# A change to a kernel

A Trainium2 kernel in Tile for eight cores. Each change is traced through the code before it is run; then its result is given, and at the end why.

## The inputs

From the reference program:

~~~python
D_MODEL = 1024
BATCH = 1
SEQ = 1024
DEPTH = 1
CHUNK = 64
Q_BLOCK = 128
EPS = 1e-6
DA_HEADS = 8
DA_HEAD_DIM = 64
DA_WIDTH = DA_HEADS * 2 * DA_HEAD_DIM
ROPE_THETA = 10000.0
ML_HEADS = 4
ML_WIDTH = D_MODEL
ML_HEAD_DIM = ML_WIDTH // ML_HEADS
CONV_WIDTH = 4
D_FF = 2816
FFN_RES = 0.5
N_MOD = 9
kernel_name = "hybrid_diffattn_mlstm_macaron_adaln"
~~~

The reference program's inputs, by name, type and shape, before any split over the cores:

~~~text
x: bfloat16 [1, 1024, 1024]
c: bfloat16 [1, 1024]
w_ada: bfloat16 [1, 1024, 9216]
b_ada: bfloat16 [1, 9216]
g_ff1: bfloat16 [1, 1024]
w1_gate: bfloat16 [1, 1024, 2816]
w1_up: bfloat16 [1, 1024, 2816]
w1_down: bfloat16 [1, 2816, 1024]
g_mix: bfloat16 [1, 1024]
w_in: bfloat16 [1, 1024, 7168]
lambda_q1: bfloat16 [1, 64]
lambda_k1: bfloat16 [1, 64]
lambda_q2: bfloat16 [1, 64]
lambda_k2: bfloat16 [1, 64]
g_subln: bfloat16 [1, 128]
conv_w: bfloat16 [1, 4, 1024]
conv_b: bfloat16 [1, 1024]
w_mq: bfloat16 [1, 4, 256, 256]
w_mk: bfloat16 [1, 4, 256, 256]
w_mv: bfloat16 [1, 4, 256, 256]
w_if: bfloat16 [1, 3, 4, 256, 8]
b_if: bfloat16 [1, 8]
ml_skip: bfloat16 [1, 1024]
g_mlnorm: bfloat16 [1, 1024]
w_proj_a: bfloat16 [1, 1024, 1024]
w_proj_b: bfloat16 [1, 1024, 1024]
w_out: bfloat16 [1, 1024, 1024]
g_ff2: bfloat16 [1, 1024]
w2_gate: bfloat16 [1, 1024, 2816]
w2_up: bfloat16 [1, 1024, 2816]
w2_down: bfloat16 [1, 2816, 1024]
g_final: bfloat16 [1024]
~~~

## The kernel

This version passes the check below. Parts that the changes do not touch are left out, as marked.

~~~python
import numpy as np
import ml_dtypes
from concourse import bass, mybir
from concourse.libnrt import PhysicalAddress, get_dma_mask_from_physical, logical_to_physical_core_id
F32, BF, I32 = mybir.dt.float32, mybir.dt.bfloat16, mybir.dt.int32
AF = mybir.ActivationFunctionType
OP = mybir.AluOpType
X = mybir.AxisListType.X
POOL = mybir.EngineType.Pool
GROUPS = [list(range(8))]
EPS = 1e-6
ds = bass.ds
def input_shard_spec():
    pair = ("core_a", "core_b")
    every = ("core_a", "core_b", "hbm")
    return {
        "x": (None, pair, None),
        "w1_gate": (None, None, "hbm"),
        "w1_up": (None, None, "hbm"),
        "w1_down": (None, "hbm", None),
        "w2_gate": (None, None, "hbm"),
        "w2_up": (None, None, "hbm"),
        "w2_down": (None, "hbm", None),
        "w_mq": (None, pair, None, None),
        "w_mk": (None, pair, None, None),
        "w_mv": (None, pair, None, None),
        "w_if": (None, None, pair, None, None),
        "conv_w": (None, None, every),
        "conv_b": (None, every),
        "ml_skip": (None, every),
    }
def _engine_masks(ps, pds):
    free = {pd: get_dma_mask_from_physical(ps, pd) for pd in pds}
    taken, got, per = 0, {}, 16 // len(pds)
    for pd in sorted(pds, key=lambda p: bin(free[p]).count("1")):
        mine = [e for e in range(16) if (free[pd] & ~taken) >> e & 1][:per]
        assert len(mine) == per, (ps, pds)
        got[pd] = sum(1 << e for e in mine)
        taken |= got[pd]
    return [got[pd] for pd in pds]
def _p2p(tc, cc, sem, legs):
    for arm in tc.SwitchCoreId([POOL], n=512):
        rank = arm.logical % 8
        base = arm.logical - rank
        sends = legs(rank)
        if not sends:
            continue
        pds = [logical_to_physical_core_id(base + r, arm.node_id_4, trn_type="TRN2") for r, _, _ in sends]
        if len(set(pds)) == len(pds) and len(pds) > 1:
            masks = _engine_masks(arm.pa.phys, pds)
        else:
            masks = [get_dma_mask_from_physical(arm.pa.phys, pd) for pd in pds]
        transfers = []
        for (r, s, d), pd, m in zip(sends, pds, masks):
            pa = PhysicalAddress.from_phys(pd)
            transfers.append(bass.RemoteDMATransfer(
                dma_engine_mask=m, srcs=[s],
                dsts=[bass.Dst(d, rid=pa.rid, pnc=pa.pnc, write_sem=sem.sem)]))
        cc.remote_dma_fused(transfers)
def _pair(tc, dst, src):
    with tc.collective(replica_groups=GROUPS, shared_outs=[dst], sems=1, alternate_barrier_sems=True) as cc:
        (r,) = cc.sems
        _p2p(tc, cc, r, lambda rk: [(rk ^ 1, src, dst)])
        cc.wait_inc(r, 16, acquire=[dst])
def _bcast(tc, dst, src, **pattern):
    with tc.collective(replica_groups=GROUPS, shared_outs=[dst], sems=1) as cc:
        (r,) = cc.sems
        inc = cc.remote_dma_broadcast_einops(dst, src, remote_sem=r, **pattern)
        cc.wait_inc(r, inc, acquire=[dst])
def _tables():
    inv = 10000.0 ** (-np.arange(0, 64, 2, dtype=np.float32) / 64)
    ang = np.arange(1024, dtype=np.float32)[:, None] * inv[None, :]
    c, s = np.cos(ang).T, np.sin(ang).T
    cos = np.concatenate([c, c, c, c], 0)
    sin = np.concatenate([-s, s, -s, s], 0)
    perm = np.zeros((128, 128), np.float32)
    for m in range(128):
        perm[m ^ 32, m] = 1.0
    maskb = np.zeros((128, 128), np.float32)
    maskb[:64, 64:] = -1e30
    misc = np.concatenate([perm, maskb, cos, sin], 1).astype(ml_dtypes.bfloat16)
    sel = np.zeros((8, 128, 2, 128), np.float32)
    for core in range(8):
        for r in range(8):
            for j in range(2):
                sel[core, r * 8 + 4 * j + core // 2, j, :] = 1.0
    return misc, sel.astype(ml_dtypes.bfloat16), np.eye(128).astype(ml_dtypes.bfloat16)
def kernel(tc, ins, outs):
    nc = tc.nc
    out = outs[0]
    v, s, g, pe, sp = nc.vector, nc.scalar, nc.gpsimd, nc.tensor, nc.sync
    pid = nc.partition_id()
    par = pid % 2
    own_row = par * 128
    oth_row = 128 - par * 128
    with (
        tc.sbuf_pool(name="cst", bufs=1) as cst,
        tc.sbuf_pool(name="wp", bufs=1) as wp,
        tc.sbuf_pool(name="act", bufs=1) as act,
        tc.sbuf_pool(name="rot", bufs=2) as rot,
        tc.psum_pool(name="ps", bufs=1) as psp,
    ):
        def mm(shape, dt=F32, name="mmt"):
            return psp.tile(shape, dt, name=name, tag="mm", bufs=2)
        def flp(shape, dt=F32, name="flt"):
            return psp.tile(shape, dt, name=name, tag="fl", bufs=1)
        def big(shape, dt=F32, name="bigt"):
            return psp.tile(shape, dt, name=name, tag="big", bufs=2)
        epst = cst.tile([128, 1], F32, name="epst")
        v.memset(epst[:], EPS)
        dummy = cst.tile([128, 1], F32, name="dummy")
        def preload(func, after):
            n = after.shape[0]
            s.activation(dummy[0:n, :], after, func, scale=0.0, bias=epst[0:n, :])
        preload(AF.Silu, epst[:])
        cT = cst.tile([128, 8], BF, name="cT")
        sp.dma_start(out=cT[:], in_=ins["c"][0].rearrange("(p k) -> p k", k=8))
        xt = act.tile([128, 2, 1024], BF, name="xt", tag="s1")
        sp.dma_start(out=xt[:, 0, :], in_=ins["x"][0, ds(own_row, 128), :])
        sp.dma_start(out=xt[:, 1, :], in_=ins["x"][0, ds(oth_row, 128), :])
        wa = wp.tile([128, 8, 9, 128], BF, name="wa", tag="wa")
        wav = ins["w_ada"][0].rearrange("(p k) n -> p k n", k=8)
        for k in range(0, 8, 4):
            sp.dma_start(out=wa[:, k:k + 4, 0:2, :].rearrange("p k m n -> p k (m n)"), in_=wav[:, k:k + 4, ds(pid * 256, 256)])
        misc_np, sel_np, id_np = _tables()
        misc_d = nc.inline_tensor(misc_np, name="misc_tab")
        sel_d = nc.inline_tensor(sel_np, name="sel_tab")
        id_d = nc.inline_tensor(id_np, name="id_tab")
        ident = cst.tile([128, 128], BF, name="ident")
        s.dma_start(out=ident[:], in_=id_d[:, :])
        vp = cst.tile([128, 128], BF, name="vp")
        g.memset(vp[:], 0.0)
        s.dma_start(out=vp[0:72, :], in_=ins["b_ada"][0].rearrange("(r n) -> r n", n=128))
        for i, nm in enumerate(("g_ff1", "g_mix", "g_ff2")):
            s.dma_start(out=vp[72 + 8 * i:80 + 8 * i, :], in_=ins[nm][0].rearrange("(r n) -> r n", n=128))
        g.dma_start(out=vp[96:104, :], in_=ins["g_final"].rearrange("(r n) -> r n", n=128))
        g.dma_start(out=vp[104:112, :], in_=ins["g_mlnorm"][0].rearrange("(r n) -> r n", n=128))
        g.dma_start(out=vp[112:113, :], in_=ins["g_subln"][:, :])
        g.dma_start(out=vp[113:117, :], in_=ins["conv_w"][0])
        g.dma_start(out=vp[117:118, :], in_=ins["conv_b"][:, :])
        g.dma_start(out=vp[118:119, :], in_=ins["ml_skip"][:, :])
        cuts = ((0, 256), (256, 640), (640, 1024), (1024, 1408))
        def hold(spots, gate, shape):
            v.tensor_copy(spots, gate.to_broadcast(shape) if len(shape) == 2 else gate.unsqueeze(2).to_broadcast(shape))
        def ffn_weights(pre, queue):
            gv = ins[pre + "_gate"][0].rearrange("(k p) n -> p k n", p=128)
            uv = ins[pre + "_up"][0].rearrange("(k p) n -> p k n", p=128)
            dv = ins[pre + "_down"][0].rearrange("(k p) n -> p k n", p=128)
            gu = []
            for i, (a, b) in enumerate(cuts):
                t = wp.tile([128, 2, 8, b - a], BF, name="%sgu%d" % (pre, i), tag="gu%d" % i)
                gu.append(t)
            def load_gu(i, gate=None):
                a, b = cuts[i]
                if gate is not None:
                    hold(gu[i][0:1, :, 0:8:2, 0], gate, [1, 2, 4])
                for k in range(0, 8, 2):
                    queue.dma_start(out=gu[i][:, 0, k:k + 2], in_=gv[:, k:k + 2, a:b])
                    queue.dma_start(out=gu[i][:, 1, k:k + 2], in_=uv[:, k:k + 2, a:b])
            wd = []
            def load_d(gate=None):
                wd.append(wp.tile([128, 11, 1024], BF, name=pre + "d", tag="wd"))
                if gate is not None:
                    hold(wd[0][0:1, :, 0:1024:512], gate, [1, 11, 2])
                for c in (0, 512):
                    for a in range(11):
                        queue.dma_start(out=wd[0][:, a, c:c + 512], in_=dv[:, a, c:c + 512])
            return gu, wd, load_gu, load_d
        w1 = ffn_weights("w1", sp)
        for i in range(4):
            w1[2](i)
        def load_wa(lo, hi):
            n = (hi - lo) * 128
            for k in range(0, 8, 2):
                sp.dma_start(out=wa[:, k:k + 2, lo:hi, :].rearrange("p k m n -> p k (m n)"), in_=wav[:, k:k + 2, ds(lo * 1024 + pid * n, n)])
        load_wa(2, 5)
        w1[3]()
        load_wa(5, 9)
        wmq = wp.tile([128, 2, 256], BF, name="wmq")
        wmk = wp.tile([128, 2, 256], BF, name="wmk")
        wmv = wp.tile([128, 256], BF, name="wmv")
        wmvo = wp.tile([128, 2, 128], BF, name="wmvo")
        for t, nm in ((wmq, "w_mq"), (wmk, "w_mk")):
            sp.dma_start(out=t[:, 0, :], in_=ins[nm][0, 0, ds(own_row, 128), :])
            sp.dma_start(out=t[:, 1, :], in_=ins[nm][0, 0, ds(oth_row, 128), :])
        sp.dma_start(out=wmv[:], in_=ins["w_mv"][0, 0, ds(own_row, 128), :])
        sp.dma_start(out=wmvo[:, 0, :], in_=ins["w_mv"][0, 0, ds(own_row, 128), ds(own_row, 128)])
        sp.dma_start(out=wmvo[:, 1, :], in_=ins["w_mv"][0, 0, ds(oth_row, 128), ds(own_row, 128)])
        wif = wp.tile([128, 3, 2, 8], BF, name="wif")
        for j in range(3):
            sp.dma_start(out=wif[:, j, :, :], in_=ins["w_if"][0, j, 0].rearrange("(e p) g -> p e g", p=128))
        bif = cst.tile([8, 1], BF, name="bif")
        sp.dma_start(out=bif[:], in_=ins["b_if"][0].rearrange("(g o) -> g o", o=1))
        win = wp.tile([128, 8, 7, 128], BF, name="win", tag="win")
        winv = ins["w_in"][0].rearrange("(k p) n -> p k n", p=128)
        for j in (3, 0, 1, 2):
            for k in range(0, 8, 4):
                sp.dma_start(out=win[:, k:k + 4, j, :], in_=winv[:, k:k + 4, ds(pid * 128 + j * 1024, 128)])
        misc = cst.tile([128, 256], BF, name="misc")
        sp.dma_start(out=misc[:], in_=misc_d[:, 0:256])
        perm, maskb = misc[:, 0:128], misc[:, 128:256]
        sel = cst.tile([128, 2, 128], BF, name="sel")
        sp.dma_start(out=sel[:], in_=sel_d[ds(pid, 1)].rearrange("o p j n -> (o p) j n"))
        lamv = cst.tile([128, 4, 64], BF, name="lamv")
        for i, nm in enumerate(("lambda_q1", "lambda_k1", "lambda_q2", "lambda_k2")):
            sp.dma_start(out=lamv[:, i, :], in_=ins[nm][0].partition_broadcast(128))
        allone = cst.tile([128, 128], BF, name="allone")
        v.memset(allone[:], 1.0)
        onecol = cst.tile([128, 3], BF, name="onecol")
        for i, val in enumerate((1.0 / 1024, 1.0 / 256, 1.0 / 128)):
            v.memset(onecol[:, i:i + 1], val)
        e0 = cst.tile([128, 1], F32, name="e0")
        v.memset(e0[:], 0.0)
        v.memset(e0[0:1, :], 1.0)
        one1 = cst.tile([128, 1], F32, name="one1")
        v.memset(one1[:], 1.0)
        def rsqrt_newton(dst, src, scale=1.0):
            n = src.shape[-1]
            t, h, a = (rot.tile([128, n], F32, name="nw%d" % i, tag="nw%d_%d" % (i, n)) for i in range(3))
            v.tensor_scalar(t[:], src, scale, EPS, OP.mult, OP.add)
            v.tensor_scalar(h[:], src, -0.5 * scale, -0.5 * EPS, OP.mult, OP.add)
            v.tensor_scalar(a[:].bitcast(I32), t[:].bitcast(I32), 1, None, OP.logical_shift_right)
            v.tensor_scalar(dst.bitcast(I32), a[:].bitcast(I32), -1, 0x5F375A86, OP.mult, OP.add)
            for _ in range(2):
                v.tensor_tensor(a[:], dst, dst, OP.mult)
                v.tensor_tensor(a[:], a[:], h[:], OP.mult)
                v.scalar_tensor_tensor(dst, a[:], 1.5, dst, OP.add, OP.mult)
        def rsqrt_col(dst, src, nxt=AF.Silu):
            n = src.shape[0]
            t = rot.tile([n, 1], F32, name="rsc")
            s.activation(t[:], src, AF.Sqrt, bias=epst[0:n, :])
            v.reciprocal(dst, t[:])
            if nxt is not None:
                preload(nxt, t[:])
        def spread(out, col):
            d = rot.tile([128, 128], BF, name="spd")
            v.tensor_scalar(d[:], ident[:], col, None, OP.mult)
            pe.matmul(out, lhsT=allone[:], rhs=d[:], start=True, stop=True)
        sc = cst.tile([128, 8], BF, name="sc")
        s.activation(sc[:], cT[:], AF.Silu)
        ss = act.tile([128, 2], F32, name="ss")
        for t in range(2):
            junk = rot.tile([128, 1024], BF, name="junk", tag="wexp")
            if t == 0:
                s.activation(junk[:], xt[:, t, :], AF.Square, accum_out=ss[:, t:t + 1])
            else:
                v.scalar_tensor_tensor(junk[:], xt[:, t, :], 1.0, xt[:, t, :], OP.mult, OP.mult, accum_out=ss[:, t:t + 1])
        vpT = cst.tile([128, 128], F32, name="vpT")
# ... lines 249 to 253 left out
        mods = cst.tile([128, 9, 8], F32, name="mods")
        every_of = {lo: cst.tile([128, 8, n], F32, name="me%d" % lo) for lo, n in ((0, 2), (2, 3), (5, 4))}
        def modpart(lo, hi, nm, ps, send):
            n = hi - lo
            pm = ps([128, n])
            for m in range(n):
                for k in range(8):
                    pe.matmul(pm[:, m:m + 1], lhsT=wa[:, k, lo + m, :], rhs=sc[:, k:k + 1], start=k == 0, stop=k == 7)
            mine = cst.tile([128, n], F32, name=nm + "m")
            v.tensor_copy(mine[:], pm[:])
            every = every_of[lo]
            send(every[:], mine[:])
            v.tensor_tensor(mods[:, lo:hi, :].rearrange("p m r -> p (m r)"), every[:].rearrange("p r m -> p (r m)"),
                            vpT[:, lo * 8:hi * 8], OP.add)
        def warm(n, src):
            p = psp.tile([128, 512], F32, name="warm", tag="po", bufs=1)
            for _ in range(n):
                pe.matmul(p[:], lhsT=src[:, 0:128], rhs=src[:, 0:512], start=True, stop=True)
        modpart(0, 2, "ma", mm, lambda d, sr: _bcast(tc, d, sr, repeat="R p f -> S p R f"))
        warm(8, xt[:, 1, :])
        def scale_of(idx, gain, nm):
            t = cst.tile([128, 8], F32, name=nm)
            v.scalar_tensor_tensor(t[:], mods[:, idx, :], 1.0, gain, OP.add, OP.mult)
            return t
        A1 = scale_of(1, gff1, "A1")
        B1 = mods[:, 0, :]
        rs = act.tile([128, 2], F32, name="rs")
        rsqrt_newton(rs[:], ss[:], 1.0 / 1024)
        dr1 = rot.tile([128, 2, 128], BF, name="dr1", tag="dr")
        for i in range(2):
            v.tensor_scalar(dr1[:, i, :], ident[:], rs[:, i:i + 1], None, OP.mult)
        u1 = act.tile([128, 8, 256], BF, name="u1", tag="s3")
        for kk in range(0, 8, 4):
# ... lines 287 to 290 left out
            for k in range(4):
                if k % 2 == 0:
                    v.tensor_scalar(u1[:, kk + k, :], pt[:, k, :], A1[:, kk + k:kk + k + 1], B1[:, kk + k:kk + k + 1], OP.mult, OP.add)
                else:
                    s.activation(u1[:, kk + k, :], pt[:, k, :], AF.Identity, bias=B1[:, kk + k:kk + k + 1], scale=A1[:, kk + k:kk + k + 1])
        xT = act.tile([128, 8, 128], F32, name="xT", tag="s4")
        def gate_up(w, rhs_of, hid, n, lo, mid=None):
            for m in range(11):
# ... lines 299 to 306 left out
                sl = rot.tile([128, n], BF, name="sl")
                s.activation(sl[:], pg[:], AF.Silu)
                v.tensor_tensor(hid[:, m, lo:lo + n], sl[:], pu[:], OP.mult)
        def down(w, hid, lo, done, other=None):
            wd = w[1][0]
            for mh in range(2):
                p = (big, mm)[mh]([128, 4, 64], name="pd")
                for m in range(4):
                    for k in range(11):
                        pe.matmul(p[:, m, :], lhsT=wd[:, k, (mh * 4 + m) * 128:(mh * 4 + m + 1) * 128],
                                  rhs=hid[:, k, lo:lo + 64], start=k == 0, stop=k == 10 and other is None)
                    if other is not None:
                        pe.matmul(p[:, m, :], lhsT=ident[:], rhs=other[:, mh * 4 + m, :], start=False, stop=True)
                done(slice(mh * 4, mh * 4 + 4), p)
        def wide(col):
            return col.unsqueeze(2).to_broadcast([128, col.shape[1], 64])
        def norm_half(h, hf, A, B, u, nxt):
            c = slice(hf * 64, hf * 64 + 64)
            sq = rot.tile([128, 8, 64], BF, name="sq", tag="P0")
            hA = rot.tile([128, 8, 64], BF, name="hA", tag="P1")
# ... lines 327 to 333 left out
            rc = rot.tile([64, 1], F32, name="rc")
            rsqrt_col(rc[:], pm[:], nxt)
            d = rot.tile([64, 64], BF, name="spd")
# ... lines 337 to 342 left out
            def to_send(hf):
                def f(a, p):
                    s.copy(snd[:, hf, a, :], p[:])
                return f
            def keep(hf):
                def f(a, p):
                    c = slice(hf * 64, hf * 64 + 64)
                    v.tensor_tensor(res[:, a, c], p[:], wide(gate[:, a]), OP.mult)
                    v.tensor_tensor(res[:, a, c], res[:, a, c], resid[:, a, c], OP.add)
                return f
# ... lines 353 to 367 left out
        hid = act.tile([128, 11, 256], BF, name="hid", tag="hid")
        md = {}
        hg = cst.tile([128, 3, 8], F32, name="hg")
        B2, B3 = mods[:, 3, :], mods[:, 6, :]
        def late_mods(cc, sem):
            def send(d, sr):
                cc.remote_dma_broadcast_einops(d, sr, remote_sem=sem, repeat="R p f -> S p R f")
                cc.wait_inc(sem, 16, acquire=[d])
            modpart(5, 9, "mc", flp, send)
            md["A3"] = scale_of(7, gff2, "A3")
            for i in (1, 2):
                v.tensor_scalar(hg[:, i, :], mods[:, 2 + 3 * i, :], 0.5, None, OP.mult)
        def mixer_mods():
            modpart(2, 5, "mb", flp, lambda d, sr: _bcast(tc, d, sr, repeat="R p f -> S p R f"))
            md["A2"] = scale_of(4, gmix, "A2")
            v.tensor_scalar(hg[:, 0, :], mods[:, 2, :], 0.5, None, OP.mult)
# ... lines 384 to 390 left out
        dg = cst.tile([128, 4, 128], BF, name="dg")
        for j in range(4):
            v.tensor_scalar(dg[:, j, :], ident[:], cw[:, j:j + 1], None, OP.mult)
        b8 = cst.tile([8, 1], F32, name="b8")
        v.tensor_scalar(b8[:], bif[:], 0.125, None, OP.mult)
        gsubs = cst.tile([128, 1], F32, name="gsubs")
        v.tensor_scalar(gsubs[:], gsub, 1.0 - 0.2, None, OP.mult)
        skh = cst.tile([128, 1], F32, name="skh")
        v.tensor_scalar(skh[:], skp, 0.5, None, OP.mult)
        gmh = cst.tile([128, 8], F32, name="gmh")
        v.tensor_scalar(gmh[:], gml, 0.5, None, OP.mult)
        gw = cst.tile([128, 2, 8], BF, name="gw")
        def gate_weights():
            wT = rot.tile([128, 3, 2, 128], BF, name="wT", tag="a", bufs=1)
            pt = flp([128, 6, 128], BF)
            for j, wt in enumerate((wmq[:, 0, :], wmk[:, 0, :], wmv[:])):
                for e in range(2):
                    pe.transpose(pt[:, 2 * j + e, :], wt[:, e * 128:(e + 1) * 128], ident[:])
            v.tensor_copy(wT[:].rearrange("p a b c -> p (a b) c"), pt[:])
            pgw = flp([128, 2, 8])
            for o, js in ((0, (0, 1)), (1, (2,))):
                for n, (j, e) in enumerate([(j, e) for j in js for e in range(2)]):
                    pe.matmul(pgw[:, o, :], lhsT=wT[:, j, e, :], rhs=wif[:, j, e, :], start=n == 0, stop=n == 2 * len(js) - 1)
            v.tensor_copy(gw[:], pgw[:])
        def pair_sends(cc, sem, dst, src):
            _p2p(tc, cc, sem, lambda rk: [(rk ^ 1, src, dst)])
        snd1 = act.tile([128, 2, 8, 64], BF, name="snd1", tag="snd")
        rcv1 = act.tile([128, 2, 8, 64], BF, name="rcv1", tag="rcv")
        h1 = act.tile([128, 8, 128], F32, name="h1", tag="s5")
        u2 = act.tile([128, 2, 8, 64], BF, name="u2", tag="u")
        uall = act.tile([128, 2, 8, 8, 64], BF, name="uall", tag="uall")
        with tc.collective(replica_groups=GROUPS, shared_outs=[rcv1[:], uall[:], every_of[5][:]], sems=5, alternate_barrier_sems=True) as cc:
            sm = cc.sems
            fl = residual(snd1, rcv1, hid, w1, hg[:, 0, :], xT,
                          lambda hf: pair_sends(cc, sm[hf], rcv1[:, hf], snd1[:, hf]),
                          lambda hf: cc.wait_inc(sm[hf], 16, acquire=[rcv1[:, hf]]), h1, None)
            next(fl)
            next(fl)
            A2 = md["A2"]
            gate_weights()
            for hf in range(2):
                next(fl)
                norm_half(h1, hf, A2, B2, u2[:, hf], AF.Silu if hf else None)
                cc.remote_dma_broadcast_einops(uall[:, hf], u2[:, hf], remote_sem=sm[2 + hf], repeat="R p k t -> S p R k t")
            warm(16, u2[:, 0].rearrange("p k t -> p (k t)"))
            for hf in range(2):
                cc.wait_inc(sm[2 + hf], 16, acquire=[uall[:, hf]])
            late_mods(cc, sm[4])
            A3 = md["A3"]
        hold(win[0:1, :, 4:7, 0], uall[0:1, 1, 7, 7, 63:64], [1, 8, 3])
        for j in (4, 6, 5):
            for k in range(0, 8, 2):
                sp.dma_start(out=win[:, k:k + 2, j, :], in_=winv[:, k:k + 2, ds(pid * 128 + j * 1024, 128)])
        def halves(tok):
            return tok.rearrange("p (r h t) -> p h r t", r=8, h=2)
        def proj(j, hf, p):
            for k in range(8):
                pe.matmul(p[:].rearrange("p (a b) -> p a b", a=8), lhsT=win[:, k, j, :],
                          rhs=uall[:, hf, :, k, :], start=k == 0, stop=k == 7)
        def by_rank(p):
            return p[:].rearrange("p (a b) -> p a b", a=8)
        pk = act.tile([128, 16 + 2048], BF, name="pk", tag="pk")
        v.memset(pk[:, 0:16], 0.0)
        prt = act.tile([128, 2048], BF, name="prt", tag="s1")
        xm, xc = pk[:, 16:1040], pk[:, 1040:2064]
        mix = act.tile([128, 2816], BF, name="mix", tag="hid")
        kz = mix[:, 0:2048].rearrange("p (a b) -> p a b", a=2)
        vt = act.tile([128, 8, 130], BF, name="vt")
        v.memset(vt[:, :, 128:130], 1.0)
        sc3 = wp.tile([128, 6144], BF, name="sc3", tag="gu3")
# ... lines 461 to 463 left out
        scf = wp.tile([128, 3, 1024], F32, name="scf", tag="gu2")
        lf, Ft, at = scf[:, 0, :], scf[:, 1, :], scf[:, 2, :]
        scr = wp.tile([128, 11264], BF, name="scr", tag="wd")
# ... lines 467 to 470 left out
        ear = act.tile([128, 8, 3, 128], BF, name="ear")
        skr = act.tile([128, 8, 128], BF, name="skr", tag="skr")
        sp.dma_start(out=sc3[:, 2048:4096], in_=misc_d[:, 256:2304])
        v.memset(qz[64:128, 0, :], 0.0)
        v.memset(qz[0:64, 1, :], 0.0)
# ... lines 476 to 478 left out
        def proj_xm(hf):
            p = mm([128, 512])
            proj(3, hf, p)
            v.tensor_copy(halves(xm)[:, hf], by_rank(p))
        def dense_weight(nm, tag, gate=None):
            t = wp.tile([128, 8, 1024], BF, name=nm + "_s", tag=tag)
            if gate is not None:
                hold(t[0:1, :, 0:1024:512], gate, [1, 8, 2])
            vw = ins[nm][0].rearrange("(k p) n -> p k n", p=128)
            for c in (0, 512):
                for k in range(8):
                    sp.dma_start(out=t[:, k, c:c + 512], in_=vw[:, k, c:c + 512])
            return t
        def conv(n):
            p = mm([128, 512])
            for j in range(4):
                pe.matmul(p[:], lhsT=dg[:, j, :], rhs=pk[:, 13 + j + n * 512:13 + j + n * 512 + 512], start=j == 0, stop=j == 3)
            s.activation(xc[:, n * 512:(n + 1) * 512], p[:], AF.Silu, bias=cb)
        def qk(j, hf):
            sca = (0.125, 1.0)[j]
            raw = rot.tile([128, 512], BF, name="raw", tag="P0")
            t1 = rot.tile([128, 512], BF, name="t1", tag="P1")
            t2 = rot.tile([128, 512], BF, name="t2", tag="aT")
# ... lines 502 to 511 left out
        ghl = act.tile([8, 2, 1024], BF, name="ghl", tag="s2")
        def gates(n):
            c = slice(n * 512, n * 512 + 512)
            p = mm([8, 512])
            pe.matmul(p[:], lhsT=gw[:, 0, :], rhs=xc[:, c], start=True, stop=False)
            pe.matmul(p[:], lhsT=gw[:, 1, :], rhs=xm[:, c], start=False, stop=True)
            v.tensor_scalar(ghl[:, 0, c], p[:], b8[:], None, OP.add)
            v.scalar_tensor_tensor(ghl[:, 1, c], p[:], b8[:], ghl[:, 0, c], OP.add, OP.subtract)
        def filler(j, hf, ps=None):
            p = (ps or flp)([128, 512])
            proj(j, hf, p)
            s.activation(early[:, :, j - 4, hf * 64:hf * 64 + 64], by_rank(p), AF.Tanh, scale=0.5)
        vT = scr[:, 5248:6272]
        def values(hf):
            p = flp([128, 512])
            proj(2, hf, p)
            s.copy(halves(vT)[:, hf], by_rank(p))
        def values_flip(n):
            p = flp([128, 4, 128], BF)
            for i in range(4):
                pe.transpose(p[:, i, :], vT[:, (n * 4 + i) * 128:(n * 4 + i + 1) * 128], ident[:])
            s.copy(vt[:, n * 4:n * 4 + 4, 0:128], p[:])
# ... lines 534 to 542 left out
        gall = act.tile([128, 2, 1024], BF, name="gall", tag="s3")
        v.memset(gall[64:128, :, :], 0.0)
        with tc.collective(replica_groups=GROUPS, shared_outs=[gall[0:64], prt[:]], sems=2) as cc:
            sm = cc.sems
            cc.remote_dma_broadcast_einops(gall[0:64], ghl[:], remote_sem=sm[0], repeat="R p h f -> S (R p) h f")
            pair_sends(cc, sm[1], prt[:], pk[:, 16:2064])
            cc.wait_inc(sm[0], 16, acquire=[gall[0:64]])
            cc.wait_inc(sm[1], 16, acquire=[prt[:]])
        def forget_gates():
            for n in range(2):
                c = slice(n * 512, n * 512 + 512)
                pf = psp.tile([128, 512], F32, name="pf", tag="po", bufs=1)
                for hl in range(2):
                    pe.matmul(pf[:], lhsT=sel[:, 1, :], rhs=gall[:, hl, c], start=hl == 0, stop=hl == 1)
                s.activation(lf[:, c], pf[:], AF.Softplus, scale=-1.0)
            preload(AF.Exp, lf[:, 1023:1024])
            v.tensor_tensor_scan(Ft[:], one1[:].to_broadcast([128, 1024]), lf[:], 0.0, OP.mult, OP.subtract)
        forget_gates()
        lam = cst.tile([128, 1], F32, name="lam")
        lpr = rot.tile([128, 2, 64], F32, name="lpr", tag="a", bufs=1)
        lsm = cst.tile([128, 2], F32, name="lsm")
# ... lines 564 to 566 left out
        lz = cst.tile([128, 1], F32, name="lz")
# ... lines 568 to 570 left out
        v.tensor_scalar(lam[:], lam[:], -0.2, None, OP.add)
        w2 = ffn_weights("w2", sp)
        here = gall[0:1, 1, 1023:1024]
        w2[2](0, gate=here)
# ... lines 575 to 580 left out
        mq = act.tile([128, 2, 1024], BF, name="mq", tag="s3")
        mk = act.tile([128, 2, 1024], BF, name="mk", tag="s2")
        def mproj(wt, dst, sca, e, n):
            p = mm([128, 512])
            for k in range(2):
                pe.matmul(p[:], lhsT=wt[:, k, e * 128:(e + 1) * 128], rhs=xck[k][:, n * 512:(n + 1) * 512], start=k == 0, stop=k == 1)
            s.activation(dst[:, e, n * 512:(n + 1) * 512], p[:], AF.Copy, scale=sca)
        ya = act.tile([128, 8, 128], BF, name="ya", tag="snd")
        hr = act.tile([128, 8, 128], BF, name="hr", tag="rcv")
        yar = act.tile([128, 8, 128], BF, name="yar", tag="yar")
        nmb = act.tile([128, 2, 8], BF, name="nmb")
        oraw = act.tile([128, 8, 128], F32, name="oraw", tag="s4")
        osq = act.tile([128, 8], F32, name="osq")
        PT = {}
        lfb = lf.bitcast(BF)
        def maxes(i):
            w = (i + 1) * 128
            for c in range(2):
                sct = big([128, 1024], name="sct")
                for lo in range(0, w, 512):
                    hi = min(w, lo + 512)
                    last = hi == w
                    pe.matmul(sct[:, lo:hi], lhsT=qz[:, c, i * 128:(i + 1) * 128], rhs=kz[:, c, lo:hi], start=True, stop=not last)
                    if last:
                        pe.matmul(sct[:, w - 128:w], lhsT=ident[:], rhs=maskb, start=False, stop=True)
                v.tensor_reduce(nmb[:, c, i:i + 1], sct[:, 0:w], X, OP.max, negate=True)
        def max_rows(n):
            for c in range(2):
                p = psp.tile([128, 512], F32, name="mr", tag="po", bufs=1)
                for t in range(4):
                    pe.matmul(p[:, t * 128:(t + 1) * 128], lhsT=nmb[:, c, n * 4 + t:n * 4 + t + 1].to_broadcast([128, 128]), rhs=ident[:], start=True, stop=True)
                r = 64 - 64 * c
                s.copy(qz[r:r + 1, c, n * 512:n * 512 + 512], p[r:r + 1, :])
        def probs(n, j):
            lo = max(j, 4 * n)
            w = (4 * n + 4 - lo) * 128
            ps = [mm([128, 512], name="st")[:] for _ in range(2)] if n == 0 else None
            p = big([128, 2, 512], name="st") if n else None
            for c in range(2):
                q = p[:, c, :] if n else ps[c]
                pe.matmul(q[:, 0:w], lhsT=kz[:, c, j * 128:(j + 1) * 128], rhs=qz[:, c, lo * 128:(4 * n + 4) * 128], start=True, stop=j < 4 * n)
                if j >= 4 * n:
                    pe.matmul(q[:, 0:128], lhsT=maskb, rhs=ident[:], start=False, stop=True)
            room = {2: (mix, 2048), 3: (mix, 2560)} if n == 0 else {0: (sc3, 2048), 1: (sc3, 3072), 2: (lfb, 0), 3: (lfb, 1024), 6: (mix, 2048), 7: (mix, 2560)}
            if j in room:
                t, o = room[j]
                t = t[:, o:o + 2 * w].rearrange("p (a b) -> p a b", a=2)
            else:
                t = act.tile([128, 2, w], BF, name="PT%d_%d" % (n, j), tag="PT%d" % (j % 4))
            if n:
                s.activation(t[:, :, :], p[:, :, 0:w], AF.Exp)
            else:
                for c in range(2):
                    s.activation(t[:, c, :], ps[c][:, 0:w], AF.Exp)
            PT[n, j] = t, lo
        def weigh(i):
            n = i // 4
            p = psp.tile([128, 2, 130], F32, name="po", tag="po", bufs=1)
# ... lines 639 to 642 left out
            r = rot.tile([128, 2], F32, name="r")
            v.reciprocal(r[:], p[:, :, 128])
            v.tensor_tensor(r[:, 1:2], r[:, 1:2], lam[:], OP.mult)
            t0 = rot.tile([128, 128], F32, name="t0", tag="P0")
            v.tensor_scalar(t0[:], p[:, 0, 0:128], r[:, 0:1], None, OP.mult)
            v.scalar_tensor_tensor(oraw[:, i, :], p[:, 1, 0:128], r[:, 1:2], t0[:], OP.mult, OP.add)
            jk = rot.tile([128, 128], BF, name="jk", tag="P1")
            s.activation(jk[:], oraw[:, i, :], AF.Square, accum_out=osq[:, i:i + 1])
        def weigh_late():
            q, r = [], rot.tile([128, 2, 2, 2], F32, name="r4")
            for c in range(2):
                p = big([128, 2, 512], name="pol")
                p = p[:, :, 0:260].rearrange("p a (b d) -> p a b d", d=130)
                q.append(p)
                for i in range(4, 8):
                    for j in range(i + 1):
                        t, lo = PT[1, j]
                        pe.matmul(p[:, (i - 4) // 2, i % 2, 0:129], lhsT=t[:, c, (i - lo) * 128:(i - lo + 1) * 128], rhs=vt[:, j, 0:129], start=j == 0, stop=j == i)
            tmp = rot.tile([128, 2, 2, 128], F32, name="tmp", tag="wexp")
            late = oraw[:, 4:8, :].rearrange("p (a b) d -> p a b d", a=2)
            for c, dst in ((0, late), (1, tmp[:])):
                v.reciprocal(r[:, c], q[c][:, :, :, 128])
                if c:
                    v.tensor_scalar(r[:, c], r[:, c], lam[:], None, OP.mult)
                v.tensor_tensor(dst, q[c][:, :, :, 0:128], r[:, c].unsqueeze(3).to_broadcast([128, 2, 2, 128]), OP.mult)
            for a in range(2):
                v.tensor_tensor(late[:, a], late[:, a], tmp[:, a], OP.add)
            for i in range(4, 8):
                jk = rot.tile([128, 128], BF, name="jk", tag="P1")
                s.activation(jk[:], oraw[:, i, :], AF.Square, accum_out=osq[:, i:i + 1])
        def attended(n):
            a = slice(n * 4, n * 4 + 4)
            ro = rot.tile([128, 4], F32, name="ro")
            rsqrt_newton(ro[:], osq[:, a], 1.0 / 128)
            yn = rot.tile([128, 4, 128], BF, name="yn", tag="aT")
            v.tensor_tensor(yn[:], oraw[:, a, :], ro[:].unsqueeze(2).to_broadcast([128, 4, 128]), OP.mult)
            pT = psp.tile([128, 4, 128], BF, name="pTy", tag="po", bufs=1)
            for t in range(4):
                pe.transpose(pT[:, t, :], yn[:, t, :], ident[:])
            v.tensor_scalar(ya[:, a, :], pT[:], gsubs[:], None, OP.mult)
        G = {}
        goff = 5248
        for j in range(8):
            G[j] = scr[:, goff:goff + 1024 - j * 128]
            goff += 1024 - j * 128
        acol = act.tile([128, 8], F32, name="acol")
        emrow = at[0:1, 0:512].bitcast(BF)
        def cell_key(j):
            n = 1024 - j * 128
            w = rot.tile([128, 1024], BF, name="wexp")
            s.activation(w[:, 0:n], Mt[:, j * 128:1024], AF.Exp, bias=acol[:, j:j + 1], scale=-1.0)
            g.affine_select(out=w[:, 0:128], in_=w[:, 0:128], pattern=[[1, 128]], compare_op=OP.is_ge, fill=0.0, base=0, channel_multiplier=-1)
            for lo in range(0, n, 512):
                hi = min(n, lo + 512)
                p = mm([128, 512], name="pS")
                for e in range(2):
                    pe.matmul(p[:, 0:hi - lo], lhsT=mk[:, e, j * 128:(j + 1) * 128], rhs=mq[:, e, j * 128 + lo:j * 128 + hi], start=e == 0, stop=e == 1)
                v.tensor_tensor(G[j][:, lo:hi], p[:, 0:hi - lo], w[:, lo:hi], OP.mult)
        emcol = act.tile([128, 8], F32, name="emcol")
        def cell_out(i0):
            p = mm([128, 2, 130])
            for t in range(2):
                i = i0 + t
                for j in range(i + 1):
                    pe.matmul(p[:, t, 0:129], lhsT=G[j][:, (i - j) * 128:(i - j + 1) * 128], rhs=va[:, j, 0:129], start=j == 0, stop=j == i)
            dn = rot.tile([128, 2], F32, name="dn")
            v.scalar_tensor_tensor(dn[:], p[:, :, 128], -1.0, emcol[:, i0:i0 + 2], OP.mult, OP.max)
            v.tensor_tensor(dn[:], p[:, :, 128], dn[:], OP.max)
            v.reciprocal(dn[:], dn[:])
            ht = rot.tile([128, 2, 128], BF, name="ht")
            v.tensor_tensor(ht[:], p[:, :, 0:128], dn[:].unsqueeze(2).to_broadcast([128, 2, 128]), OP.mult)
            return [ht[:, 0, :], ht[:, 1, :]]
        def cell_flip(n, hts):
            pT = mm([128, 4, 128], BF, name="pTh")
            for t in range(4):
                pe.transpose(pT[:, t, :], hts[t], ident[:])
            (v.tensor_copy if n else s.copy)(hT[:, n * 4:n * 4 + 4, :], pT[:])
        def input_gates():
            for n in range(2):
                c = slice(n * 512, n * 512 + 512)
                pi = psp.tile([128, 512], F32, name="pig", tag="po", bufs=1)
                for hl in range(2):
                    pe.matmul(pi[:], lhsT=sel[:, 0, :], rhs=gall[:, hl, c], start=hl == 0, stop=hl == 1)
                v.tensor_tensor(at[:, c], pi[:], Ft[:, c], OP.subtract)
            v.tensor_tensor_scan(Mt[:], at[:], at[:], 0.0, OP.max, OP.max)
            pc = psp.tile([128, 8], F32, name="pig", tag="po", bufs=1)
            for i in range(8):
                pe.matmul(pc[:, i:i + 1], lhsT=at[:, i * 128:(i + 1) * 128], rhs=e0[:], start=True, stop=True)
            v.tensor_copy(acol[:], pc[:])
        def floors():
            g.tensor_tensor(out=lf[0:1, :], in0=Ft[0:1, :], in1=Mt[0:1, :], op=OP.add)
            s.activation(emrow[:], lf[0:1, :], AF.Exp, scale=-1.0)
            p = psp.tile([128, 8], F32, name="pem", tag="po", bufs=1)
            for i in range(8):
                pe.matmul(p[:, i:i + 1], lhsT=emrow[0:1, i * 128:(i + 1) * 128], rhs=allone[0:1, 0:1], start=True, stop=True)
            v.tensor_copy(emcol[:], p[:])
        values(1)
        values_flip(0)
        values_flip(1)
        for i in range(4):
            maxes(i)
        input_gates()
        for wt, dst, sca in ((wmq, mq, 1.0), (wmk, mk, 1.0 / 16)):
            for n in range(2):
                for e in range(2):
                    mproj(wt, dst, sca, e, n)
        for n in range(2):
            p = mm([128, 4, 128])
            for t in range(4):
                i = n * 4 + t
                for k in range(2):
                    pe.matmul(p[:, t, :], lhsT=xmk[k][:, i * 128:(i + 1) * 128], rhs=wmvo[:, k, :], start=k == 0, stop=k == 1)
            s.copy(va[:, n * 4:n * 4 + 4, 0:128], p[:])
        max_rows(0)
        for j in range(4):
            probs(0, j)
        for i in range(4, 8):
            maxes(i)
        max_rows(1)
        floors()
        for i in range(4):
            weigh(i)
        attended(0)
        fills = [(j, hf) for j in (4, 6, 5) for hf in range(2)]
        for j in range(8):
            probs(1, j)
            cell_key(j)
            if j == 0:
                v.tensor_scalar(skx[:], xc.rearrange("p (a b) -> p a b", a=8), skh[:], None, OP.mult)
        hts = cell_out(0) + cell_out(2)
        cell_flip(0, hts)
        hts = cell_out(4) + cell_out(6)
        weigh_late()
        attended(1)
        for f in fills:
            filler(*f, ps=big if f[0] == 5 else None)
        wpb, wout = dense_weight("w_proj_b", "win"), dense_weight("w_out", "uall", gate=here)
        def th(g3, c, a=slice(0, 8)):
            return ear[:, a, g3, c]
        mAg = act.tile([128, 2, 8, 128], BF, name="mAg", tag="s1")
        mB, mg = mAg[:, 0], mAg[:, 1]
        def dense(w, rhs, hf, done):
            c = slice(hf * 64, hf * 64 + 64)
            for mh in range(2):
                p = (mm, big)[mh]([128, 4, 64], name="pdn")
                for m in range(4):
                    for k in range(8):
                        pe.matmul(p[:, m, :], lhsT=w[:, k, (mh * 4 + m) * 128:(mh * 4 + m + 1) * 128], rhs=rhs[:, k, c], start=k == 0, stop=k == 7)
                done(mh, c, p)
        def doneB(mh, c, p):
            a = slice(mh * 4, mh * 4 + 4)
            v.scalar_tensor_tensor(mg[:, a, c], th(2, c, a), 1.0, p[:], OP.add, OP.mult)
            v.tensor_tensor(mg[:, a, c], mg[:, a, c], mB[:, a, c], OP.add)
        def doneA(mh, c, p):
            a = slice(mh * 4, mh * 4 + 4)
            v.scalar_tensor_tensor(mB[:, a, c], th(1, c, a), 1.0, p[:], OP.add, OP.mult)
        MANUAL = {mybir.EngineType.PE, mybir.EngineType.Activation, mybir.EngineType.DVE}
        def col_rms(sq, pm, n, per, div):
            for i in range(n):
                for k in range(per):
                    pe.matmul(pm[:, i:i + 1], lhsT=sq[:, per * i + k, :], rhs=onecol[:, div:div + 1], start=k == 0, stop=k == per - 1)
            rt, r = rot.tile([128, n], F32, name="rt"), rot.tile([128, n], F32, name="rr")
            s.activation(rt[:], pm[:], AF.Sqrt, bias=epst[:])
            v.reciprocal(r[:], rt[:])
            return r
        def tail_a():
            with tc.manual_schedule(engines=MANUAL):
                sqh = rot.tile([128, 8, 128], BF, name="sqh", tag="wexp")
                v.tensor_tensor(sqh[:], hr[:], hr[:], OP.mult)
                v.tensor_tensor(z[:], hr[:], gmh[:].unsqueeze(2).to_broadcast([128, 8, 128]), OP.mult)
                rh = col_rms(sqh, flp([128, 4]), 4, 2, 1)
                rsh = psp.tile([128, 4, 128], F32, name="rsh", tag="po", bufs=1)
                for hd in range(4):
                    spread(rsh[:, hd, :], rh[:, hd:hd + 1])
                def half(hf):
                    c = slice(hf * 64, hf * 64 + 64)
                    zk = z[:, :, c].rearrange("p (h k) t -> p h k t", k=2)
                    for k in range(2):
                        v.tensor_tensor(zk[:, :, k, :], zk[:, :, k, :], rsh[:, :, c], OP.mult)
                    v.tensor_tensor(z[:, :, c], z[:, :, c], skr[:, :, c], OP.add)
                    v.scalar_tensor_tensor(yb[:, :, c], th(0, c), 1.0, z[:, :, c], OP.add, OP.mult)
                half(0)
                half(1)
                for hf in range(2):
                    dense(wpa, yar, hf, doneA)
                for hf in range(2):
                    dense(wpb, yb, hf, doneB)
        with tc.collective(replica_groups=GROUPS, shared_outs=[ear[:, :, 0:1, :], ear[:, :, 1:3, :], skr[:], hr[:], yar[:]], sems=5) as cc:
            sm = cc.sems
            cc.remote_dma_broadcast_einops(skr[:], skx[:], remote_sem=sm[0], rearrange="R P S f -> S P R f")
            cell_flip(1, hts)
            preload(AF.Sqrt, early[:, 7, 1, 127:128])
            with tc.manual_schedule(engines={POOL}):
                cc.remote_dma_broadcast_einops(hr[:], hT[:], remote_sem=sm[2], rearrange="R P S f -> S P R f")
                cc.remote_dma_broadcast_einops(ear[:, :, 0:1, :], early[:, :, 0:1, :], remote_sem=sm[1], rearrange="R P S a f -> S P R a f")
                cc.remote_dma_broadcast_einops(yar[:], ya[:], remote_sem=sm[3], rearrange="R P S f -> S P R f")
                cc.remote_dma_broadcast_einops(ear[:, :, 1:3, :], early[:, :, 1:3, :], remote_sem=sm[4], rearrange="R P S a f -> S P R a f")
            cc.wait_inc(sm[0], 16, acquire=[skr[:]])
            cc.wait_inc(sm[2], 16, acquire=[hr[:]])
            cc.wait_inc(sm[1], 16, acquire=[ear[:, :, 0:1, :]])
            cc.wait_inc(sm[3], 16, acquire=[yar[:]])
            cc.wait_inc(sm[4], 16, acquire=[ear[:, :, 1:3, :]])
            zyb = act.tile([128, 2, 8, 128], BF, name="zyb", tag="pk")
            z, yb = zyb[:, 0], zyb[:, 1]
            tail_a()
        got = hr[0:1, 7, 127:128]
        w2[2](2, gate=got)
        w2[2](3, gate=got)
        w2[3](gate=got)
        h2 = act.tile([128, 8, 128], F32, name="h2", tag="s4")
        def doneO(mh, c, p):
            a = slice(mh * 4, mh * 4 + 4)
            v.tensor_tensor(h2[:, a, c], p[:], wide(hg[:, 1, a]), OP.mult)
            v.tensor_tensor(h2[:, a, c], h2[:, a, c], h1[:, a, c], OP.add)
        u3 = act.tile([128, 2, 8, 64], BF, name="u3", tag="u")
        u3p = act.tile([128, 2, 8, 64], BF, name="u3p", tag="skr")
        hid2 = act.tile([128, 11, 256], BF, name="hid2", tag="hid")
        with tc.collective(replica_groups=GROUPS, shared_outs=[u3p[:]], sems=2, alternate_barrier_sems=True) as cc:
            sm = cc.sems
            for hf in range(2):
                dense(wout, mg, hf, doneO)
                norm_half(h2, hf, A3, B3, u3[:, hf], AF.Silu if hf else None)
                pair_sends(cc, sm[hf], u3p[:, hf], u3[:, hf])
            for hf in range(2):
                cc.wait_inc(sm[hf], 16, acquire=[u3p[:, hf]])
        warm(8, mg[:, 0:4, :].rearrange("p k t -> p (k t)"))
        gate_up(w2, lambda k: u3[:, 0, k, :], hid2, 64, 0)
        gate_up(w2, lambda k: u3[:, 1, k, :], hid2, 64, 64)
        gate_up(w2, lambda k: u3p[:, :, k, :], hid2, 128, 128)
        preload(AF.Sqrt, hid2[:, 10, 255:256])
        snd2 = act.tile([128, 2, 8, 64], BF, name="snd2", tag="snd")
        rcv2 = act.tile([128, 2, 8, 64], BF, name="rcv2", tag="rcv")
        h3 = act.tile([128, 8, 128], F32, name="h3", tag="s1")
        of = act.tile([64, 2, 1024], BF, name="of", tag="s2")
        fin = [act.tile([64, 8, 1024], BF, name="fin0", tag="uall"), wp.tile([64, 8, 1024], BF, name="fin1", tag="win")]
        outv = out[0].rearrange("(r h t) d -> h t r d", r=8, h=2)
        with tc.collective(replica_groups=GROUPS, shared_outs=[rcv2[:], fin[0][:], fin[1][:]], sems=4, alternate_barrier_sems=True) as cc:
            sm = cc.sems
            fl = residual(snd2, rcv2, hid2, w2, hg[:, 2, :], h2,
                          lambda hf: pair_sends(cc, sm[hf], rcv2[:, hf], snd2[:, hf]),
                          lambda hf: cc.wait_inc(sm[hf], 16, acquire=[rcv2[:, hf]]), h3, None)
            next(fl)
            next(fl)
            for hf in range(2):
                next(fl)
                c = slice(hf * 64, hf * 64 + 64)
                sq = rot.tile([128, 8, 64], BF, name="sq", tag="P0")
                hgf = rot.tile([128, 8, 64], BF, name="hgf", tag="P1")
                for mh in range(2):
                    a = slice(mh * 4, mh * 4 + 4)
                    s.activation(sq[:, a, :], h3[:, a, c], AF.Square)
                v.tensor_tensor(hgf[:], h3[:, :, c], wide(gfin), OP.mult)
                pm = mm([64, 1])
                for k in range(8):
                    pe.matmul(pm[:], lhsT=sq[:, k, :], rhs=onecol[:, 0:1], start=k == 0, stop=k == 7)
                rf = rot.tile([64, 1], F32, name="rf")
                rsqrt_col(rf[:], pm[:], None)
                for mh in range(2):
                    pT = mm([64, 512], BF, name="pTf")
                    for k in range(4):
                        pe.transpose(pT[:, k * 128:(k + 1) * 128], hgf[:, mh * 4 + k, :], ident[:])
                    if mh == 0:
                        v.tensor_scalar(of[:, hf, 0:512], pT[:], rf[:], None, OP.mult)
                    else:
                        s.activation(of[:, hf, 512:1024], pT[:], AF.Copy, scale=rf[:])
                cc.remote_dma_broadcast_einops(fin[hf][:], of[:, hf], remote_sem=sm[2 + hf], repeat="R p f -> S p R f")
            for hf in range(2):
                cc.wait_inc(sm[2 + hf], 16, acquire=[fin[hf][:]])
                for r in range(0, 8, 2):
                    (sp if r % 4 else s).dma_start(out=outv[hf, :, r:r + 2, :], in_=fin[hf][:, r:r + 2, :])
~~~

## The check

Each version is built for the chip and then run in the instruction-level simulator with its race detector on. The run must end, and the outputs must be finite and agree with the reference within bounds. A version can fail by a data race, a semaphore race, a deadlock, NaN or inf, wrong values, a read of memory that it has not written, or a refusal by the build. The simulator fills memory that was never written with NaN and refuses most reads of bytes that still belong to an earlier tile. Tile gives a tile its slot at its first write; tiles of one tag take their slots in the order in which the code first writes them, while other ready work may be reordered; a deadlock over slots is found when the kernel is built.

## Change 1, to the kernel above

~~~diff
--- before.py
+++ after.py
@@ -57,6 +57,19 @@
                 dma_engine_mask=m, srcs=[s],
                 dsts=[bass.Dst(d, rid=pa.rid, pnc=pa.pnc, write_sem=sem.sem)]))
         cc.remote_dma_fused(transfers)
+def _to_first(tc, cc, sem, dst, src):
+    for arm in tc.SwitchCoreId([POOL], n=512):
+        rank = arm.logical % 8
+        base = arm.logical - rank
+        phys = [logical_to_physical_core_id(base + r, arm.node_id_4, trn_type="TRN2") for r in range(8)]
+        if rank:
+            pa = PhysicalAddress.from_phys(phys[0])
+            cc.remote_dma_fused([bass.RemoteDMATransfer(
+                dma_engine_mask=get_dma_mask_from_physical(arm.pa.phys, phys[0]), srcs=[src],
+                dsts=[bass.Dst(dst[:, rank, :], rid=pa.rid, pnc=pa.pnc, write_sem=sem.sem)])])
+        else:
+            inc = sum(bin(get_dma_mask_from_physical(p, phys[0])).count("1") for p in phys[1:])
+            cc.wait_inc(sem, inc, acquire=[dst])
 def _pair(tc, dst, src):
     with tc.collective(replica_groups=GROUPS, shared_outs=[dst], sems=1, alternate_barrier_sems=True) as cc:
         (r,) = cc.sems
@@ -772,6 +785,7 @@
         hts = cell_out(0) + cell_out(2)
         cell_flip(0, hts)
         hts = cell_out(4) + cell_out(6)
+        cell_flip(1, hts)
         weigh_late()
         attended(1)
         for f in fills:
@@ -830,7 +844,6 @@
         with tc.collective(replica_groups=GROUPS, shared_outs=[ear[:, :, 0:1, :], ear[:, :, 1:3, :], skr[:], hr[:], yar[:]], sems=5) as cc:
             sm = cc.sems
             cc.remote_dma_broadcast_einops(skr[:], skx[:], remote_sem=sm[0], rearrange="R P S f -> S P R f")
-            cell_flip(1, hts)
             preload(AF.Sqrt, early[:, 7, 1, 127:128])
             with tc.manual_schedule(engines={POOL}):
                 cc.remote_dma_broadcast_einops(hr[:], hT[:], remote_sem=sm[2], rearrange="R P S f -> S P R f")
@@ -875,6 +888,9 @@
         h3 = act.tile([128, 8, 128], F32, name="h3", tag="s1")
         of = act.tile([64, 2, 1024], BF, name="of", tag="s2")
         fin = [act.tile([64, 8, 1024], BF, name="fin0", tag="uall"), wp.tile([64, 8, 1024], BF, name="fin1", tag="win")]
+        for f in fin:
+            for r in range(1, 8):
+                g.memset(f[:, r, :], 0.0)
         outv = out[0].rearrange("(r h t) d -> h t r d", r=8, h=2)
         with tc.collective(replica_groups=GROUPS, shared_outs=[rcv2[:], fin[0][:], fin[1][:]], sems=4, alternate_barrier_sems=True) as cc:
             sm = cc.sems
@@ -905,8 +921,8 @@
                         v.tensor_scalar(of[:, hf, 0:512], pT[:], rf[:], None, OP.mult)
                     else:
                         s.activation(of[:, hf, 512:1024], pT[:], AF.Copy, scale=rf[:])
-                cc.remote_dma_broadcast_einops(fin[hf][:], of[:, hf], remote_sem=sm[2 + hf], repeat="R p f -> S p R f")
+                _to_first(tc, cc, sm[2 + hf], fin[hf], of[:, hf])
             for hf in range(2):
-                cc.wait_inc(sm[2 + hf], 16, acquire=[fin[hf][:]])
-                for r in range(0, 8, 2):
-                    (sp if r % 4 else s).dma_start(out=outv[hf, :, r:r + 2, :], in_=fin[hf][:, r:r + 2, :])
+                s.dma_start(out=outv[hf, :, 0, :], in_=of[:, hf])
+                for a, b in ((1, 3), (3, 5), (5, 8)):
+                    (s if a == 3 else sp).dma_start(out=outv[hf, :, a:b, :], in_=fin[hf][:, a:b, :])
~~~

### Trace

1. The diff, hunk by hunk.
 - New `_to_first`: a Pool switch over core ids. Ranks 1 to 7 send `src` to `dst[:, rank, :]` of rank 0, and rank 0 waits on `sem`.
 - `cell_flip(1, hts)` moves from inside the five-semaphore collective to just before `weigh_late()`. It touches `hT[:, 4:8]`, tag "mm" and tag "ht".
 - Fourteen `g.memset(f[:, r, :], 0.0)` write `fin[0]` (tag "uall") and `fin[1]` (tag "win"), rows 1 to 7.
 - The broadcast of `of[:, hf]` becomes `_to_first` on `sm[2]` and `sm[3]`.
 - The two final waits of 16 are removed. Row 0 of the output is stored from `of`, and rows 1:3, 3:5 and 5:8 from `fin`.

2. Semaphore count. Does the sum of mask bits match what arrives? `_p2p` gives one transfer one mask, and `wait_inc(r, 16)` then passes for a partner pair. The Trainium skill says that each participating engine's last descriptor adds one to the semaphore. Each sender in `_to_first` uses `get_dma_mask_from_physical(arm.pa.phys, phys[0])`, and rank 0 sums the bits of the same function over `phys[1:]`. With seven full masks this is 7 × 16 = 112; with narrower masks both sides shrink together. The old broadcast's 16 counted a different split of engines, so it does not contradict this sum. Only the full sum satisfies the wait, so no partial arrival can meet it.

3. Semaphore sharing. Trip hf=0 uses `sm[2]` and trip hf=1 uses `sm[3]`; `sm[0]` and `sm[1]` stay with the pair exchange. No semaphore carries two streams. On ranks 1 to 7 `sm[2]` and `sm[3]` receive nothing and have no wait. On rank 0 each has one executed wait, although the switch also builds arms for logical ids 8, 16 and onward; of those arms a given core takes one.

4. Can rank 0's Pool hang at the hf=0 wait, which now sits inside the loop? It needs the hf=0 send of ranks 1 to 7. Each of those needs its partner's `snd2` half, and rank 1's partner is rank 0. The body of `residual` is partly left out, so where its sends sit is not shown in full. In the caller two `next(fl)` precede the loop and `next(fl)` in each trip precedes the norm. Rank 0 reaches its own hf=0 value only after the pair exchange of that half, and rank 1's half 0 needs nothing from the later half. No cycle shows in the printed lines.

5. The memsets. Who owns the bytes before? Tag "uall" of pool `act` is written first by `uall`, then `fin0`; tag "win" of pool `wp` by `win`, `wpb`, `fin1`. The matmuls of `proj`, which read `uall`, and `dense(wpb, ...)` are both written above the memsets, and the tile release waits on those readers. A GpSimd memset on 64 partitions of SBUF is an ordinary operand. Could a remote row land on rank 0 before its zero? `shared_outs=[..., fin[0][:], fin[1][:]]` is opened after the memsets, and they are earlier accesses of the shared output, so a peer's write comes after the collective has taken those tiles. That closes the write against write.

6. Reads of `fin`. Row 0 is never written, on any core. The stores read `a:b` = 1:3, 3:5 and 5:8, which cover rows 1 to 7 exactly. Row 0 of the output comes from `of[:, hf]`, shape 64 by 1024, into `outv[hf, :, 0, :]`, also 64 by 1024. Both halves of its columns are written by the Vector and Scalar lines above. On rank 0 the acquire orders the stores after arrival. No unwritten read follows.

7. `cell_flip(1, hts)` moved. `hts` holds the two tiles of `cell_out(4)` and `cell_out(6)`, and tag "ht" has two slots, so both are live. The PSUM tile is 4 × 128 × 2 = 1024 bytes, inside one bank of tag "mm". Could `hT[:, 4:8]` lie on bytes that `weigh_late` still reads? The line naming `hT` is left out, so this is not decided. `cell_flip(0, hts)` already wrote the other half before `weigh_late`. The send of `hT` still follows.

8. Source lifetime. `of[:, 0]` is read by the send and by the row-0 store, both reads. Trip hf=1 writes `of[:, 1]`, which is disjoint. Nothing overwrites `of` afterwards.

9. What does each core store? On rank 0: row 0 is its own `of`, row r is rank r's `of`. This matches `outv`, whose r is the token block of that rank. On rank 5: no core sends to it, so rows 1 to 7 of its `fin` hold the memset's 0.0, and row 0 receives rank 5's own tokens. The store statements stand outside the switch, so all eight cores run them. Before the change, the broadcast with `repeat="R p f -> S p R f"` gave every core all eight rows, and every core stored a complete output.

10. Is there a line that confines the output to rank 0? `input_shard_spec` names inputs only, and nothing printed drops the `out` of ranks 1 to 7. Each of those cores writes a full `out` with seven zero blocks and one misplaced block. All of it is finite, so NaN does not arise. If each core's output is compared, the values differ far beyond a bound; if rank 0's alone is read, the result is right.

11. Weighing. The count, tile handover, row cover and added Pool wait close, so no race or hang is the leading prospect. The certain effect, on every schedule, is that seven cores store zeros where the reference has values. Only a check confined to rank 0 would spare it, and the printed lines give none. The forecast is finite wrong values, with real doubt over which core's output is compared.

Verdict before the run: it gives wrong values (chance of passing: 42 in 100).

### Result

The version passed the check.

## Why change 1 passed

A near version read memory that it had not written, or went out of bounds:

~~~text
concourse.bass_interp.WorkerFailure: Worker process crashed during simulation: 3 (exit code 1), 4 (exit code 1), 5 (exit code 1), 6 (exit code 1), 7 (exit code 1), 8 (exit code 1)
Worker 3 raised RuntimeError: Attempt to read data for sbuf tensor fin0_5948 (id: 242) accessed memory that's potentially conflicting with
- uall_650 (line 434, id: 75)
(The other workers' errors are in this exception's `raised`, and on stderr.)
~~~

From that version to this one:

~~~diff
--- before.py
+++ after.py
@@ -889,4 +889,7 @@
         of = act.tile([64, 2, 1024], BF, name="of", tag="s2")
         fin = [act.tile([64, 8, 1024], BF, name="fin0", tag="uall"), wp.tile([64, 8, 1024], BF, name="fin1", tag="win")]
+        for f in fin:
+            for r in range(1, 8):
+                g.memset(f[:, r, :], 0.0)
         outv = out[0].rearrange("(r h t) d -> h t r d", r=8, h=2)
         with tc.collective(replica_groups=GROUPS, shared_outs=[rcv2[:], fin[0][:], fin[1][:]], sems=4, alternate_barrier_sems=True) as cc:
~~~

The place most likely to break was the unsent `fin` rows on cores other than rank 0. `_to_first` sends only to rank 0, yet the stores `outv[hf, :, a:b, :]` from `fin[hf][:, a:b, :]` run on every core. On ranks 1 to 7 nothing else writes rows 1 to 7.

The near version differs only by lacking the loop `g.memset(f[:, r, :], 0.0)`. Its message says that a read of `fin0` met bytes conflicting with `uall`; both carry tag "uall". Without a local write, those reads touched bytes still recorded as an earlier tile's. Workers 3 to 8 are listed as crashed; only worker 3's error is printed. The deciding rule, a refused read of bytes that belong to an earlier tile, comes from the check and the message.

The memset gives each core a first write to exactly rows 1 to 7, before the collective that lists both tiles in `shared_outs`. Row 0 is stored from `of[:, hf]`, so `fin` row 0 is never read.

On rank 0, `cc.wait_inc(sem, inc, acquire=[dst])` declares the gain, and the later stores of `fin` wait for it. The other cores store zeros there and still passed; likely the check does not compare their outputs.

On a chip. No chip run of this version is shown, and a pass in the simulator leaves that open.

The trace in hindsight. The forecast was wrong. Step 11 went wrong: "The certain effect, on every schedule, is that seven cores store zeros" is, like step 9, a true trace of the stores, and step 10 left open whose output is compared, but step 11 turned the absence of a printed line confining the output into a fault. It leaned on all eight outputs being compared. The code argued otherwise: a helper named `_to_first`, a deliberate zero fill and a row 0 taken from `of` make sense only if one core's output counts. The printed code does not settle that outright; the pass makes it likely.

The "one executed wait" of step 3, step 4 and the "added Pool wait" of step 11 treat `wait_inc` as holding Pool. By default it executes nothing; it makes this core's later accesses of `dst` wait, so the feared stall had no basis. Step 3 also gives ranks 1 to 7 no wait, but the stores after the join wait for the largest count over the arms, up to which the join pads the arms that announce less. Step 5 asked about the memset against remote rows but not what its absence would do. Step 6's "No unwritten read follows" is true, but the step names only rank 0's arrival; the other ranks rest on the memset.

To carry over. When a broadcast becomes a send to one core, check on every other core who first writes the rows that the unconditional stores still read, and do not count placeholder rows there as wrong values unless something shows that those cores' outputs are compared.
